# A change to a kernel

A Trainium2 kernel in Tile. Each change is traced through the code before it is run; then its result is given, and at the end why.

## The inputs

From the reference program:

~~~python
D_MODEL = 1024
BATCH = 1
SEQ = 512
DEPTH = 1
DEC_BATCH = 1
DEC_SEQ = 32
PAST_LEN = 256
CHUNK = 64
HEAD_DIM = 64
A_HEADS = D_MODEL // HEAD_DIM
A_KV_HEADS = A_HEADS // 4
A_GROUP = A_HEADS // A_KV_HEADS
A_WINDOW = 128
A_PREV = A_WINDOW // CHUNK
B_HEADS = D_MODEL // HEAD_DIM
B_PREV = 8
B_REACH = B_PREV * CHUNK
REL_CLIP = 128
N_REL = 2 * REL_CLIP + 1
D_FF = 2816
CONV_W = 3
EPS = 1e-6
NEG_INF = -1e30
A_Q = A_HEADS * HEAD_DIM
A_KV = A_KV_HEADS * HEAD_DIM
B_W = B_HEADS * HEAD_DIM
N_IN = A_Q + 2 * A_KV + 3 * B_W + 2 * D_MODEL
SPLITS = (A_Q, A_Q + A_KV, A_Q + 2 * A_KV, A_Q + 2 * A_KV + B_W,
          A_Q + 2 * A_KV + 2 * B_W, A_Q + 2 * A_KV + 3 * B_W,
          A_Q + 2 * A_KV + 3 * B_W + D_MODEL)
kernel_name = 'hybrid_swa_sink_chunkband_convffn_step'
_drawn_inputs = setup_inputs
def setup_inputs(seed: int = 0) -> dict:
    key = jax.random.key(seed)
    ks = jax.random.split(key, 22)
    nrm = lambda k, shape, scale: scale * jax.random.normal(k, shape, jnp.float32)
    wa, wb = min(A_WINDOW, PAST_LEN), min(B_REACH, PAST_LEN)
    return {
        'x_prompt': nrm(ks[0], (BATCH, SEQ, D_MODEL), 1.0),
        'x_sample': nrm(ks[1], (DEC_BATCH, DEC_SEQ, D_MODEL), 1.0),
        'cache_a_k': nrm(ks[2], (DEPTH, DEC_BATCH, wa, A_KV_HEADS, HEAD_DIM), 1.0),
        'cache_a_v': nrm(ks[3], (DEPTH, DEC_BATCH, wa, A_KV_HEADS, HEAD_DIM), 1.0),
        'cache_b_k': nrm(ks[4], (DEPTH, DEC_BATCH, wb, B_HEADS, HEAD_DIM), 1.0),
        'cache_b_v': nrm(ks[5], (DEPTH, DEC_BATCH, wb, B_HEADS, HEAD_DIM), 1.0),
        'cache_ffn_conv': nrm(ks[6], (DEPTH, DEC_BATCH, CONV_W - 1, 2 * D_FF), 1.0),
        'norm1_g': 1.0 + nrm(ks[7], (DEPTH, D_MODEL), 0.02),
        'w_in': nrm(ks[8], (DEPTH, D_MODEL, N_IN), D_MODEL ** -0.5),
        'b_gate': nrm(ks[9], (DEPTH, 2 * D_MODEL), 0.02),
        'qn_a_g': 1.0 + nrm(ks[10], (DEPTH, HEAD_DIM), 0.02),
        'kn_a_g': 1.0 + nrm(ks[11], (DEPTH, HEAD_DIM), 0.02),
        'qn_b_g': 1.0 + nrm(ks[12], (DEPTH, HEAD_DIM), 0.02),
        'kn_b_g': 1.0 + nrm(ks[13], (DEPTH, HEAD_DIM), 0.02),
        'sinks_a': nrm(ks[14], (DEPTH, A_HEADS), 0.5),
        'rel_bias_b': nrm(ks[15], (DEPTH, N_REL, B_HEADS), 0.1),
        'w_out': nrm(ks[16], (DEPTH, D_MODEL, D_MODEL), D_MODEL ** -0.5),
        'norm2_g': 1.0 + nrm(ks[17], (DEPTH, D_MODEL), 0.02),
        'w_up': nrm(ks[18], (DEPTH, D_MODEL, 2 * D_FF), D_MODEL ** -0.5),
        'conv_w': nrm(ks[19], (DEPTH, CONV_W, 2 * D_FF), CONV_W ** -0.5),
        'conv_b': nrm(ks[20], (DEPTH, 2 * D_FF), 0.02),
        'w_down': nrm(ks[21], (DEPTH, D_FF, D_MODEL), D_FF ** -0.5),
    }
def setup_inputs(seed=0):
    import zlib
    import numpy as np
    out = dict(_drawn_inputs(seed))
    spreads = {}
    factors = {'norm1_g': 2.822,
     'b_gate': 8.0,
     'qn_a_g': 8.0,
     'kn_a_g': 2.754,
     'qn_b_g': 8.0,
     'kn_b_g': 2.8,
     'sinks_a': 34.472,
     'rel_bias_b': 8.0,
     'norm2_g': 2.814,
     'conv_b': 3.672,
     'cache_a_v': 7.834}
    for name, (base, spread) in spreads.items():
        noise = np.random.default_rng([zlib.crc32(name.encode()), seed]).standard_normal(out[name].shape)
        drawn = base * np.exp(spread * noise) if base else spread * noise
        out[name] = __import__('jax').numpy.asarray(drawn.astype(out[name].dtype))
    for name, factor in factors.items():
        out[name] = (out[name] * factor).astype(out[name].dtype)
    return out
~~~

## The kernel

This version passes the check below. Parts that the changes do not touch are left out, as marked.

~~~python
import heapq
from contextlib import ExitStack, nullcontext
import numpy as np
import concourse.bass as bass
import concourse.tile as tile
from concourse import mybir
F32 = mybir.dt.float32
F32R = mybir.dt.float32r
AF = mybir.ActivationFunctionType
ALU = mybir.AluOpType
PSUM = bass.MemoryType.PSUM
D = 1024
NP = 512
NS = 32
T = NP + NS
HALVES = ((0, 272), (272, 272))
KC = D // 128
HEADS = 16
KV = 4
CA = 128
CB = 256
FF = 2816
UT = 2 * FF // 128
GT = FF // 128
PAIRS = 8
REST = GT - 2 * PAIRS
EARLY = 5
UNITS = PAIRS // 2
H = T // 2
EPS = 1e-6
NEG = -1e30
A_BLK = 80
B_BLK = 96
LN_EXP = "natural_log_exp_and_others"
QA, KA, VA, QB, KB, VB, GA, GB = 0, 8, 10, 12, 20, 28, 36, 44
_names = (("n2", 8), ("bg", 16), ("qk", 4), ("sink", 16), ("sink_s", 4),
          ("cw0", UT), ("cw1", UT), ("cw2", UT), ("cb", UT), ("cc", 2 * UT))
COL, _o = {}, 0
for _n, _w in _names:
    COL[_n] = (_o, _o + _w)
    _o += _w
NCOLS = _o
A_T = [(0, 0, 128, 128)] + [(128 + 256 * (t - 1), 128 * (t - 1), 256, 0) for t in range(1, 4)]
B_OFF = [0, 128, 384, 768]
LAT_FIRST, LAT_ROW = 9.15, 0.35
LAT_SQ, LAT_NORM, LAT_DMA = 2.9, 6.89, 3.63
LAT_Z, LAT_SOFT, LAT_PT = 6.55, 9.34, 4.75
LAT_SOFT_S, LAT_PTS = 8.46, 1.1
PACE_A, PACE_B, PACE_S = 7.09, 5.87, 1.44
WARM = 7
START = "x0a w0 x0b x1 w1 x2 w0 x3 w1 x4 x5 x6 x7"
FIRST = 3
RESCALE = 8
GATES_B = (1, 2, 12, 12)
SOONER = 300
LATER = -300
class Stream:
    def __init__(self, nc):
        self.nc = nc
        self.clock, self.seq, self.next = 0.0, 0, 0.0
        self.tasks, self.heads = [], []
        self.live = {}
    def matmul(self, out, lhsT, rhs, **kw):
        n = 1
        for d in rhs.shape[1:]:
            n *= d
        self.clock += max(n / 2350, 0.108)
        return self.nc.tensor.matmul(out, lhsT=lhsT, rhs=rhs, **kw)
    def transpose(self, out, src, ident):
        self.clock += 0.109
        return self.nc.tensor.transpose(out, src, ident)
    def run(self, gen):
        for wait in gen:
            heapq.heappush(self.tasks, (self.clock + wait, self.seq, gen))
            self.seq += 1
            break
    def queue(self, fetch, start, needs, pace, ahead=0):
        self.heads.insert(len(self.heads) - ahead, [fetch, start, needs, None, pace])
        self.prefetch()
    def reserve(self, name, n, limit):
        while self.live.get(name, 0) + n > limit:
            self.idle()
        self.live[name] = self.live.get(name, 0) + n
    def release(self, name, n):
        self.live[name] -= n
    def prefetch(self):
        for h in self.heads[:2]:
            if h[0] is not None:
                h[3] = h[0]()
                h[0] = None
    def ready(self, now):
        if not self.heads or self.clock < self.next:
            return False
        return all(n and n[0] <= now for n in self.heads[0][2])
    def step(self):
        if self.tasks and self.tasks[0][0] <= self.clock:
            self.run(heapq.heappop(self.tasks)[2])
        elif self.ready(self.clock):
            _, start, _, loaded, pace = self.heads.pop(0)
            self.next = self.clock + pace
            self.run(start(loaded))
            self.prefetch()
    def idle(self):
        before = len(self.tasks), len(self.heads), self.seq
        self.step()
        if before == (len(self.tasks), len(self.heads), self.seq):
            self.clock += 0.1
    def flush(self):
        while self.tasks or self.heads:
            self.idle()
def body(ctx, tc, a, o):
    nc = tc.nc
    pe = Stream(nc)
    mm, transpose = pe.matmul, pe.transpose
    act = nc.scalar.activation
    V, G = nc.vector, nc.gpsimd
    rr = lambda t: t.bitcast(F32)
    const = ctx.enter_context(tc.tile_pool(name="const", bufs=1))
    wp = ctx.enter_context(tc.tile_pool(name="wp", bufs=2))
    xp = ctx.enter_context(tc.tile_pool(name="xp", bufs=1))
    psd = ctx.enter_context(tc.tile_pool(name="psd", bufs=3, space=PSUM))
    psa = ctx.enter_context(tc.tile_pool(name="psa", bufs=5, space=PSUM))
    n1 = const.tile([128, 8], F32, name="n1")
    nc.scalar.preload_act_table_set(LN_EXP)
    def bank(pool):
        return pool.tile([128, 512], F32, name="ps")
    loads = {}
    def load(out, src, kind="x"):
        with tc.issue_after(loads[kind].ins) if kind in loads else nullcontext():
            loads[kind] = nc.sync.dma_start(out=out, in_=src)
    plan = []
    for u in range(13):
        for g in range(4):
            if GATES_B[g] == u:
                plan += [GB + 2 * g, GB + 2 * g + 1]
        if u < 4:
            if u % 2 == 0:
                plan += [KA + u // 2, VA + u // 2]
            plan += [QA + 2 * u, QA + 2 * u + 1, GA + 2 * u, GA + 2 * u + 1]
        elif u < 12:
            plan += [QB + u - 4, KB + u - 4, VB + u - 4]
    sources = [a["w_in"][m] for m in plan] + [a["w_out"][m] for m in range(8)]
    ffn = len(sources)
    gate_order = list(range(2 * PAIRS, GT)) + [j + e * PAIRS for j in range(PAIRS) for e in range(2)]
    for i in gate_order:
        sources += [a["w_up"][i], a["w_up"][GT + i]]
    sources += [a["w_down"][m] for m in range(KC * REST // 8)]
    W = {}
    state = {"prepped": 0, "used": 0}
    def prep(n):
        raw = wp.tile([128, 1024], F32, name="w_raw", bufs=2)
        hi = wp.tile([128, 1024], F32R, name="w_hi")
        lo = wp.tile([128, 1024], F32R, name="w_lo")
        W[n] = (hi, lo)
        cuts = (0, 256, 1024) if n < 2 else (0, 1024)
        for c in map(slice, cuts, cuts[1:]):
            load(raw[:, c], sources[n][:, c])
            if n < ffn:
                G.tensor_scalar(hi[:, c], raw[:, c], 1.0, 1.0, ALU.mult, ALU.mult)
            else:
                nc.scalar.copy(hi[:, c], raw[:, c])
            V.tensor_tensor(lo[:, c], raw[:, c], rr(hi)[:, c], ALU.subtract)
            yield
    def prep_next():
        with tc.high_priority(LATER):
            for _ in prep(state["prepped"]):
                pass
        state["prepped"] += 1
    def weights():
        n = state["used"]
        state["used"] += 1
        while state["prepped"] < min(n + 3, len(sources)):
            prep_next()
        return W.pop(n)
    def triple(ps, w, k, c0, cn, first, last):
        ks = slice(128 * k, 128 * k + 128)
        xs, xl = (x[:, c0:c0 + cn] for x in moving[k])
        mm(ps[:, :cn], lhsT=w[0][:, ks], rhs=xs, start=first, stop=False)
        mm(ps[:, :cn], lhsT=w[0][:, ks], rhs=xl, start=False, stop=False)
        mm(ps[:, :cn], lhsT=w[1][:, ks], rhs=xs, start=False, stop=last)
    assert FIRST + 2 <= RESCALE
    moving = [None] * KC
    early, norm_done, scaled = [], [], []
    def dense(evac, pool=None):
        if not norm_done:
            return dense_first(evac)
        if early:
            pool = psa
            early.clear()
        w = weights()
        for s, (c0, cn) in enumerate(HALVES):
            ps = bank(pool or psd)
            for k in range(KC):
                triple(ps, w, k, c0, cn, k == 0, k == KC - 1)
                if k == KC - 1:
                    evac(s, c0, cn, ps[:, :cn])
                if xt:
                    rescale(state["used"], s, k)
                pe.step()
    def rescale(n, s, k):
        if n == RESCALE - 1 and k % 2 == 0:
            j = 4 * s + k // 2
            with tc.issue_after(state["left"].ins):
                V.tensor_tensor(xt[j], xt[j], rstd, ALU.mult)
        half = HALVES[0] if (n, s) == (RESCALE, 1) else HALVES[1] if (n, s) == (RESCALE + 1, 0) else None
        if half:
            c = slice(half[0], half[0] + half[1])
            row_split(k, xt[k][:, c], "n1", *(t[:, c] for t in moving[k]))
            if k == KC - 1:
                scaled.append(n)
                if n > RESCALE:
                    xt.clear()
    def interleaved(halves, ks):
        for k in ks:
            for ps, w, s in halves:
                triple(ps, w, k, *HALVES[s], k == 0, k == KC - 1)
                pe.step()
# ... lines 218 to 227 left out
        for i, (ps, _, s) in enumerate(halves):
            c0, cn = HALVES[s]
            early[i // 2][0](s, c0, cn, ps[:, :cn])
    def leave(z, ps, c0, cn):
        if not scaled:
            state["left"] = V.tensor_tensor(z, ps, rstd[:, c0:c0 + cn], ALU.mult)
            return state["left"]
        return nc.scalar.copy(z, ps)
    cols = const.tile([128, NCOLS], F32, name="cols")
    def col(name, i):
        return n1[:, i:i + 1] if name == "n1" else cols[:, COL[name][0] + i:COL[name][0] + i + 1]
    ident = const.tile([128, 128], F32, name="ident")
    ones = const.tile([128, 128], F32R, name="ones")
    V.memset(rr(ones), 1.0 / D)
    bdiag = const.tile([128, 128], F32R, name="bdiag")
# ... lines 243 to 245 left out
    eps = const.tile([128, 1], F32, name="eps")
    V.memset(eps, EPS)
    gains = const.tile([128, 4], F32, name="gains")
    qk0 = COL["qk"][0]
    def newton(st, cn, pool):
        y = pool.tile([128, 272], F32, name="t_y")[:, :cn]
        act(y, st, AF.Ln, bias=eps)
        act(y, y, AF.Exp, scale=-0.5)
        b = pool.tile([128, 272], F32, name="t_b")[:, :cn]
        act(b, y, AF.Square)
        V.scalar_tensor_tensor(b, st, eps, b, ALU.add, ALU.mult)
        return b, y
    def row_split(k, x, gname, h=None, l=None):
        if h is None:
            h = xp.tile([128, T], F32R, name=f"xh{k}")
            l = xp.tile([128, T], F32R, name=f"xl{k}")
        act(h, x, AF.Identity, scale=col(gname, k))
        V.scalar_tensor_tensor(l, x, col(gname, k), rr(h), ALU.mult, ALU.subtract)
        return h, l
    class RowNorm:
        def __init__(self, slots, tmp):
            self.slots, self.tmp, self.n, self.sums = slots, tmp, 0, []
            self.r = xp.tile([128, T], F32, name="rstd")
        def row(self, x, e):
            q = self.slots.tile([128, T], F32, name="s")
# ... lines 271 to 282 left out
        def finish(self):
            yield LAT_FIRST if xt else LAT_ROW
            with tc.high_priority(SOONER):
                for c0, cn in HALVES:
                    st = bank(psa)[:, :cn]
                    mm(st, lhsT=rr(ones), rhs=self.sum[:, c0:c0 + cn], start=True, stop=True)
                    rs = self.r[:, c0:c0 + cn]
                    b, y = newton(st, cn, self.tmp)
                    V.scalar_tensor_tensor(rs, b, -3.0, y, ALU.add, ALU.mult)
                    V.tensor_scalar(rs, rs, -0.5, 1.0, ALU.mult, ALU.mult)
            norm_done.append(True)
    mix = ctx.enter_context(ExitStack())
    sp = mix.enter_context(tc.tile_pool(name="sp", bufs=19, side="right"))
    att = ctx.enter_context(ExitStack())
    ap = att.enter_context(tc.tile_pool(name="ap", bufs=2))
    slot = lambda dt=F32: sp.tile([128, T], dt, name="s")
# ... lines 299 to 301 left out
        mm(warm, lhsT=zeros[:, :128], rhs=zeros[:, :512], start=i == 0, stop=i == WARM - 1)
# ... lines 303 to 305 left out
    for step in START.split():
# ... lines 307 to 309 left out
        else:
            c = {"": slice(0, T), "a": slice(0, HALVES[0][1]), "b": slice(HALVES[0][1], T)}[step[2:]]
            load(xt[n][:, c], a["x"][n][:, c])
            if c.start == 0:
                moving[n] = [xp.tile([128, T], F32R, name=f"x{p}{n}") for p in "hl"]
# ... lines 315 to 326 left out
    def head_norm(gi, write):
        def task(s, c0, cn, ps):
            z = ap.tile([128, 272], F32, name="z", bufs=4)[:, :cn]
            sq = ap.tile([128, 272], F32, name="t_sq", bufs=2)[:, :cn]
            sqh = ap.tile([128, 272], F32R, name="t_sqh")[:, :cn]
            sql = ap.tile([128, 272], F32R, name="t_sql")[:, :cn]
# ... lines 333 to 345 left out
            zn = ap.tile([128, 272], F32, name="zn")[:, :cn]
# ... lines 347 to 349 left out
        def evac(s, c0, cn, ps):
            pe.run(task(s, c0, cn, ps))
        return evac
    def split(dst_hi, dst_lo, src, e=V):
        nc.scalar.copy(dst_hi, src)
        e.tensor_tensor(dst_lo, src, rr(dst_hi), ALU.subtract)
    def dup(t, own, other):
        nc.sync.dma_start(out=rr(t)[other], in_=rr(t)[own])
    def pair_rows():
        return ((0, slice(0, 64), slice(64, 128)), (1, slice(64, 128), slice(0, 64)))
    def load_q(stacks, sample, ready):
        def write(s, c0, cn, zn):
            n = min(cn, NP - c0)
            for hh, own, other in pair_rows():
                q = stacks[hh]
                nc.scalar.copy(q[own, c0:c0 + n], zn[own, :n])
                V.tensor_tensor(q[other, c0:c0 + n], zn[own, :n], rr(q)[own, c0:c0 + n], ALU.subtract)
            if s == 1:
                sample(zn[:, NP - c0:NP - c0 + NS])
                ready.append(pe.clock + LAT_NORM)
        return write
# ... lines 371 to 386 left out
        def evac(s, c0, cn, ps):
            leave(z[:, c0:c0 + cn], ps, c0, cn)
            if s == 1:
                pe.run(task())
        return evac
    def softmax(p, tiles, mx, sinkcol):
        n = len(tiles)
        nm = ap.tile([128, 4], F32, name="nm", bufs=3)[:, :n]
        V.tensor_scalar(nm, mx, -1.0, 1.0, ALU.mult, ALU.mult)
        sm = ap.tile([128, 4], F32, name="sm", bufs=4)[:, :n]
        for t, sl in enumerate(tiles):
            act(p[:, sl], p[:, sl], AF.Exp, bias=nm[:, t:t + 1], accum_out=sm[:, t:t + 1])
        if sinkcol is not None:
            es = ap.tile([128, 4], F32, name="es", bufs=3)[:, :n]
            act(es, nm, AF.Exp, bias=sinkcol)
            V.tensor_tensor(sm, sm, es, ALU.add)
        rc = ap.tile([128, 4], F32, name="rc", bufs=3)[:, :n]
        V.reciprocal(rc, sm)
        for t, sl in enumerate(tiles):
            G.tensor_scalar(p[:, sl], p[:, sl], rc[:, t:t + 1], 1.0, ALU.mult, ALU.mult)
    def scores(out, lhs, rhs, bias, floor, mx):
        ps = bank(psa)
        n = len(lhs)
        for i in range(n):
            mm(ps[:, :rhs[i].shape[1]], lhsT=lhs[i], rhs=rhs[i], start=i == 0, stop=i == n - 1)
        ps = ps[:, :out.shape[1]]
        V.tensor_tensor_reduce(out=out, in0=ps, in1=bias, op0=ALU.add, op1=ALU.max, scale=1.0,
                               scalar=floor, accum_out=mx)
    def transposed(p, blocks, n):
        ps = bank(psa)
        for src, dst in blocks:
            transpose(ps[:, dst:dst + 128], p[:, src:src + 128], ident)
        h = ap.tile([128, 512], F32R, name="pt_h", bufs=3)
        l = ap.tile([128, 512], F32R, name="pt_l", bufs=3)
        nc.scalar.copy(h[:, :n], ps[:, :n])
        V.tensor_tensor(l[:, :n], ps[:, :n], rr(h)[:, :n], ALU.subtract)
        return h, l
    def fold(po, dst, hh, n):
        own, other = ((slice(0, 64), slice(64, 128)), (slice(64, 128), slice(0, 64)))[hh]
        t = ap.tile([128, 512], F32, name="t_o", bufs=2)
        nc.scalar.copy(t[own, :n], po[other])
        V.tensor_tensor(dst[own], po[own], t[own, :n], ALU.add)
    def fetch(name, i, cols, src):
        t = ap.tile([128, cols], F32, name=name)
        v = t[:, :src.shape[1]]
        load(v, src, "bias")
        return v
    def attend_prompt(q, kh, kl, bias, floor, sinkcol, geo, groups, vt, hh, dst, dh, scored, done):
        p = ap.tile([128, 1280], F32, name="p")
        mx = ap.tile([128, 4], F32, name="mx", bufs=4)
        tiles = []
        for t, (pc, k0, n, bc) in enumerate(geo):
# ... lines 439 to 447 left out
        for blocks, n, _ in groups:
# ... lines 449 to 453 left out
        for (h, l), (_, _, prods) in zip(pts, groups):
# ... lines 455 to 462 left out
    def attend_sample(lhs, rhs, bias, floor, sinkcol, nb, rows, pv, dst, scored, done):
        n = nb * rows
        p = ap.tile([128, 288], F32, name="p_s", bufs=1)[:, :n]
        mx = ap.tile([128, 1], F32, name="mx_s")
# ... lines 467 to 471 left out
        ps = bank(psa)[:rows, :nb * 128]
        for b in range(nb):
            transpose(ps[:, 128 * b:128 * b + 128], p[:, rows * b:rows * b + rows], ident)
        pt = ap.tile([128, 3, 128], F32, name="pts", bufs=2)[:rows, :nb]
# ... lines 476 to 496 left out
    def after(x, y):
        tc.add_manual_dep(x.ins, y.ins.name,
                          mybir.DependencyInfo(mybir.DependencyClass.Sync, mybir.DependencyReason.DATA),
                          reason="batch")
    def gates(base, ids, done):
        zs, evs = [], []
        for i in ids:
            z = slot()
            def evac(s, c0, cn, ps, z=z):
                evs.append(leave(z[:, c0:c0 + cn], ps, c0, cn))
# ... lines 507 to 516 left out
    class Join:
        def __init__(self, n, fn):
            self.n, self.fn, self.zs = n, fn, None
        def gate(self, zs):
            self.zs = zs
            self.one()
        def one(self):
            self.n -= 1
            if self.n == 0:
                self.fn(self.zs)
    def load_ka(t):
        pe.reserve("k", 4, 8)
        pe.reserve("ks", 2, 2)
        kh = [ap.tile([128, NP], F32R, name="k", bufs=8) for _ in range(2)]
        kl = [ap.tile([128, NP], F32R, name="k", bufs=8) for _ in range(2)]
        sh = [ap.tile([128, 288], F32R, name="ks_hi")[:, :NS + CA] for _ in range(2)]
        sl = [ap.tile([128, 288], F32R, name="ks_lo")[:, :NS + CA] for _ in range(2)]
        raw = ap.tile([128, CB], F32, name="c_k", bufs=1)[:, :CA]
# ... lines 535 to 553 left out
    def load_va(t):
        pe.reserve("v", 2, 4)
        pe.reserve("vs", 2, 6)
        vt = ap.tile([128, 4, 2, 2, 64], F32R, name="v")
        vs = ap.tile([128, 3, 128], F32, name="v_s", bufs=3)[:A_BLK, :2]
        ready = []
        dense(load_v(vt, vs, a["ca_v"][t], o["va"][t], NP - CA, ready))
        return vt, vs, ready
    joins = [Join(4, None) for _ in range(KC)]
    def gates_b(g):
        def done(zs):
            for u in range(2):
                joins[2 * g + u].gate(zs[u])
        gates(8, (2 * g, 2 * g + 1), done)
    def gates_at(u):
        for g in range(4):
            if GATES_B[g] == u:
                gates_b(g)
    def group_a(j, ka, va):
        half = j % 2
        kh, kl, vt, vs = ka[0][half], ka[1][half], va[0], va[1]
        qsam = ap.tile([128, 4, NS], F32R, name="q_sa")
        oa = [slot() for _ in range(2)]
        def join(gz):
            for u in range(2):
                G.tensor_tensor(gz[u], gz[u], oa[u], ALU.mult)
                gate_part[2 * j + u] = gz[u]
        both = Join(6, join)
# ... lines 582 to 584 left out
        def scored():
            pe.release("q", 1)
            kuse.one()
        def finished():
            vuse.one()
            both.one()
        def finished_s():
            pe.release("vs", 1)
            both.one()
        for u in range(2):
            pe.reserve("q", 2, 5)
            st2 = [ap.tile([128, NP], F32R, name="q", bufs=5) for _ in range(2)]
            ready = []
            qready.append(ready)
            def sample(zn, u=u):
                for hh, own, other in pair_rows():
                    h = 2 * u + hh
                    nc.scalar.copy(qsam[own, h], zn[own])
                    V.tensor_tensor(qsam[other, h], zn[own], rr(qsam)[own, h], ALU.subtract)
            for hh in range(2):
                h = 4 * j + 2 * u + hh
                def start(bias, u=u, hh=hh, st2=st2, h=h):
                    sc = col("sink", h)
                    return attend_prompt(st2[hh], kh, kl, bias, sc, sc, a_geo, a_groups, vt, half,
                                         oa[u], hh, scored, finished)
                pe.queue(lambda h=h: fetch("bias", h, 512, a["alibi"][h]), start, (ready, ka[2], va[2]), PACE_A)
            dense(head_norm(0, load_q(st2, sample, ready)))
        def pv(po, pt):
            for hh, own, _ in pair_rows():
                for b in range(2):
                    mm(po[own], lhsT=vs[:, b, 64 * half:64 * half + 64],
                       rhs=pt[:, b].rearrange("p (u h q) -> p u h q", u=2, h=2)[:, :, hh, :],
                       start=b == 0, stop=b == 1, skip_group_check=True)
# ... lines 618 to 630 left out
    qs_hi = [const.tile([128, 128], F32R, name=f"qs_hi{i}") for i in range(4)]
    qs_lo = [const.tile([128, 128], F32R, name=f"qs_lo{i}") for i in range(4)]
    for x in qs_hi + qs_lo:
        V.memset(rr(x), 0.0)
    def pair_b(i, ob, one):
# ... lines 636 to 638 left out
        st2 = [ap.tile([128, NP], F32R, name="q", bufs=5) for _ in range(2)]
        qr, kr, vr = [], [], []
        def sample(zn):
            for hh, own, _ in pair_rows():
                c = 64 * (i % 2) + 32 * hh
                split(qs_hi[u][own, c:c + NS], qs_lo[u][own, c:c + NS], zn[own])
# ... lines 645 to 647 left out
        kh = [ap.tile([128, NP], F32R, name="k", bufs=8) for _ in range(2)]
        kl = [ap.tile([128, NP], F32R, name="k", bufs=8) for _ in range(2)]
        ks_hi = ap.tile([128, 288], F32R, name="ks_hi")
        ks_lo = ap.tile([128, 288], F32R, name="ks_lo")
        raw = ap.tile([128, CB], F32, name="c_k", bufs=1)
# ... lines 653 to 669 left out
        vt = ap.tile([128, 4, 2, 2, 64], F32R, name="v")
        vs = ap.tile([128, 3, 128], F32, name="v_s", bufs=3)[:B_BLK]
        def scored():
            pe.release("q", 1)
            pe.release("k", 2)
        def finished():
            pe.release("v", 1)
            one()
        for hh in range(2):
            def start(bias, hh=hh):
                return attend_prompt(st2[hh], kh[hh], kl[hh], bias, -3.0e38, None, b_geo, b_groups, vt, hh,
                                     ob, hh, scored, finished)
# ... lines 682 to 684 left out
    def group_b(g):
        obs = [slot(), slot()]
        def join(i, u):
            def run(z):
                (G if i < 6 else V).tensor_tensor(z, z, obs[u], ALU.mult)
                V.tensor_tensor(z, z, gate_part[i], ALU.add)
                h, l = slot(F32R), slot(F32R)
                split(h, l, z)
                mixed[i] = (h, l)
            return run
        for u in range(2):
            joins[2 * g + u].fn = join(2 * g + u, u)
        def scored_s():
            pe.release("ks", 2)
            pe.release("qs", 2)
        def finished_s():
            pe.release("vs", 4)
            for u in range(2):
                joins[2 * g + u].one()
        pairs = []
# ... lines 705 to 708 left out
        def pv(po, pt):
            for u in range(2):
                for hh, own, _ in pair_rows():
                    h = 2 * u + hh
                    for b in range(3):
                        mm(po[own, u], lhsT=pairs[u][0][:, b, own], rhs=pt[:, b, NS * h:NS * h + NS],
                           start=b == 0, stop=b == 2, skip_group_check=True)
        lhs, rhs = [], []
        for u in range(2):
            v = (2 * g + u) % 4
            lhs += [qs_hi[v], qs_hi[v], qs_lo[v]]
            rhs += [pairs[u][1], pairs[u][2], pairs[u][1]]
        pe.queue(lambda: fetch("bias_s", g, 288, a["rel_s"][g]),
                 lambda bias: attend_sample(lhs, rhs, bias, -3.0e38, None, 3, B_BLK, pv,
                                            obs, scored_s, finished_s),
                 pairs[1][3], PACE_S, 2)
    for g in range(4):
        group_b(g)
    gates_at(12)
    lag = 2
    w0, w1 = weights(), weights()
    halves = [(bank(psd), w0, 0), (bank(psd), w0, 1), (bank(psd), w1, 0), (bank(psa), w1, 1)]
    for k in range(KC):
        while mixed[k] is None:
            pe.idle()
        moving[k] = mixed[k]
        interleaved(halves[:2], (k,))
        if k >= lag:
# ... lines 737 to 741 left out
    fp = att.enter_context(tc.tile_pool(name="fp", bufs=50, reuse_waits="tile"))
    ft = att.enter_context(tc.tile_pool(name="ft", bufs=1, reuse_waits="tile"))
    x1 = [fp.tile([128, T], F32, name="s") for _ in range(KC)]
    for m in range(KC):
        load(x1[m], a["x"][m])
    norm = RowNorm(fp, ft)
    rstd2 = norm.r
    rows = [None] * KC
    def residual(m):
        def evac(s, c0, cn, ps):
            xs = x1[m][:, c0:c0 + cn]
            V.tensor_tensor(xs, ps, xs, ALU.add)
            if s == 1:
                rows[m] = row_split(m, x1[m], "n2")
                norm.row(x1[m], lambda k, n: V)
        return evac
    for i, (ps, _, s) in enumerate(halves):
        c0, cn = HALVES[s]
        residual(i // 2)(s, c0, cn, ps[:, :cn])
    for m in range(2, KC):
        dense(residual(m))
    moving[:] = rows
    norm_done.clear()
    mix.close()
    gp = mix.enter_context(tc.tile_pool(name="gp", bufs=19, side="right", reuse_waits="tile"))
    us = [ft.tile([128, T + 2], F32, name=f"u{i}") for i in range(2)]
    for u in us:
        V.memset(u[:, 0:2], 0.0)
    state_u = ft.tile([128, UT, 4], F32, name="state_u")
    gated = []
    carry = ft.tile([128, UT, 2], F32, name="carry")
    per = lambda name: cols[:, slice(*COL[name])]
    state_c = per("cc").rearrange("p (m r) -> p m r", r=2)
    t = ft.tile([128, UT], F32, name="t_c")
    late_g = lambda *x: tc.keep_in_program_order(G.tensor_tensor(*x))
    for r in range(2):
        late_g(carry[:, :, r], per("cw0"), state_c[:, :, r], ALU.mult)
        late_g(carry[:, :, r], carry[:, :, r], per("cb"), ALU.add)
    late_g(t, per("cw1"), state_c[:, :, 1], ALU.mult)
    late_g(carry[:, :, 0], carry[:, :, 0], t, ALU.add)
    def conv(m, n, done):
        u = us[n % 2]
        def evac(s, c0, cn, ps):
            V.tensor_tensor(u[:, 2 + c0:2 + c0 + cn], ps, rstd2[:, c0:c0 + cn], ALU.mult)
            if s == 0:
                return
            G.tensor_scalar(state_u[:, m, 0:2], u[:, NP:NP + 2], 1.0, 1.0, ALU.mult, ALU.mult)
            G.tensor_scalar(state_u[:, m, 2:4], u[:, T:T + 2], 1.0, 1.0, ALU.mult, ALU.mult)
            c = fp.tile([128, T], F32, name="s")
            act(c, u[:, 0:T], AF.Identity, scale=col("cw0", m), bias=col("cb", m))
            V.scalar_tensor_tensor(c, u[:, 1:T + 1], col("cw1", m), c, ALU.mult, ALU.add)
            G.tensor_scalar(c[:, NP:NP + 1], carry[:, m, 0:1], 1.0, 1.0, ALU.mult, ALU.mult)
            G.tensor_scalar(c[:, NP + 1:NP + 2], u[:, NP + 2:NP + 3], col("cw1", m), carry[:, m, 1:2],
                            ALU.mult, ALU.add)
            V.scalar_tensor_tensor(c, u[:, 2:T + 2], col("cw2", m), c, ALU.mult, ALU.add)
            done(c)
        dense(evac, psa if n % 2 else psd)
    rest, pairs = [], []
    homes = [gp] * 19 + [fp] * (7 * EARLY + 2 * REST - 19) + [f"x{p}{k}" for k in range(KC) for p in "hl"]
    def home():
        h = homes.pop(0) if homes else fp
        return xp.tile([128, T], F32R, name=h) if isinstance(h, str) else h.tile([128, T], F32R, name="s")
    def make_pair(v1, v2):
        b11, b12, b21, b22 = (v[:, c:c + H] for v in (v1, v2) for c in (0, H))
        t13, t24 = (fp.tile([128, T], F32, name="s") for _ in range(2))
        first, *wide = home(), (home(), home()), (home(), home()), (home(), home())
        nc.scalar.copy(first[:, :H], b11)
        V.tensor_tensor(first[:, H:], b11, rr(first)[:, :H], ALU.subtract)
        split(*wide[0], v2)
        V.tensor_tensor(t13[:, :H], b11, b12, ALU.subtract)
        V.tensor_tensor(t13[:, H:], b12, b22, ALU.subtract)
        split(*wide[1], t13)
        V.tensor_tensor(t24[:, :H], b22, t13[:, :H], ALU.add)
        V.tensor_tensor(t24[:, H:], b21, t24[:, :H], ALU.subtract)
        split(*wide[2], t24)
        ops = {"b11": (first[:, :H], first[:, H:])}
        for names, hl in zip((("b21", "b22"), ("t1", "t3"), ("t2", "t4")), wide):
            for e, name in enumerate(names):
                ops[name] = tuple(x[:, e * H:e * H + H] for x in hl)
        pairs.append(ops)
    late = []
    for n, i in enumerate(gate_order):
        part = []
        def value(c, part=part):
            act(c, c, AF.Gelu)
            part.append(c)
        def gate(c, part=part, n=n):
            v = part[0]
            V.tensor_tensor(v, v, c, ALU.mult)
            if n < REST:
                h, l = home(), home()
                split(h, l, v)
                rest.append((h, l))
                return
            late.append(v)
            if n % 2 and len(pairs) < EARLY:
                make_pair(*late)
                late.clear()
        conv(i, 2 * n, value)
        conv(GT + i, 2 * n + 1, gate)
    nc.sync.dma_start(out=o["conv"], in_=state_u)
    for j in range(0, len(late), 2):
        make_pair(late[j], late[j + 1])
    def sums():
        for n in range(KC // 2 * UNITS):
            raw = wp.tile([128, 1024], F32, name="w_raw", bufs=2)
            load(raw, a["w_pair"][n])
            wc, wd, wa, wb = (raw[:, 256 * e:256 * e + 256] for e in range(4))
            s13, s24 = (fp.tile([128, 2, 256], F32, name="s") for _ in range(2))
            s1, s3, s2, s4 = s13[:, 0], s13[:, 1], s24[:, 0], s24[:, 1]
            V.tensor_tensor(s13, raw[:, 256:768].rearrange("p (e c) -> p e c", e=2),
                            wc.unsqueeze(1).to_broadcast([128, 2, 256]), ALU.add)
            V.tensor_tensor(s2, s1, wa, ALU.add)
            V.tensor_tensor(s4, s2, wb, ALU.add)
            for x in (wa, s2, s3, s1, wb, wd, s4):
                w = fp.tile([128, 2, 256], F32R, name="s")
                nc.scalar.copy(w[:, 0], x)
                V.tensor_tensor(w[:, 1], x, rr(w)[:, 0], ALU.subtract)
                ready.append(w)
                yield
    ready = []
    making = sums()
    def operand(n, ahead=10):
        while len(ready) <= n + ahead:
            with tc.high_priority(LATER):
                if next(making, 0) == 0:
                    break
        return ready[n]
    held = {}
    def block(n):
        if n // 8 not in held:
            held[n // 8] = weights()
        hi, lo = held[n // 8]
        ks = slice(128 * (n % 8), 128 * (n % 8) + 128)
        return hi[:, ks], lo[:, ks]
    for m in range(KC):
        ps = [bank(psa if m % 2 else psd) for _ in HALVES]
        for k in range(REST):
            for s, (c0, cn) in enumerate(HALVES):
                hi, lo = block(m * REST + k)
                gh, gl = (x[:, c0:c0 + cn] for x in rest[k])
                mm(ps[s][:, :cn], lhsT=hi, rhs=gh, start=k == 0, stop=False)
                mm(ps[s][:, :cn], lhsT=hi, rhs=gl, start=False, stop=False)
                mm(ps[s][:, :cn], lhsT=lo, rhs=gh, start=False, stop=k == REST - 1)
        for s, (c0, cn) in enumerate(HALVES):
            V.tensor_tensor(x1[m][:, c0:c0 + cn], ps[s][:, :cn], x1[m][:, c0:c0 + cn], ALU.add)
        if m == KC - 2:
            operand(0)
    FACTORS = ("b11", "t2", "t3", "t1", "b21", "t4", "b22")
    nbank, nprod = 0, 0
    for m in range(0, KC, 2):
        (y11, y12), (y21, y22) = ((x[:, :H], x[:, H:]) for x in x1[m:m + 2])
        ps = []
        for _ in FACTORS:
            ps.append(bank(psd if nbank % 8 < 3 else psa)[:, :H])
            nbank += 1
        p1 = ft.tile([128, 272], F32, name="t_y")
        v2 = ft.tile([128, 272], F32, name="t_b")
        v3 = ft.tile([128, 272], F32, name="t_v")
        def leave(e):
            add, sub = ALU.add, ALU.subtract
            tt = V.tensor_tensor
            if e == 0:
                nc.scalar.copy(p1, ps[0])
                G.tensor_tensor(y11, y11, p1, add)
            elif e == 1:
                tt(v2, ps[1], p1, sub)
                tt(y12, y12, v2, sub)
            elif e == 2:
                tt(v3, ps[2], v2, add)
                tt(y22, y22, v3, add)
                G.tensor_tensor(y21, y21, v3, add)
            elif e == 3:
                tt(y22, y22, ps[3], sub)
                tt(y12, ps[3], y12, add)
                store(1, 1)
            else:
                y, r, h = ((y11, 0, 0), (y21, 1, 0), (y12, 0, 1))[e - 4]
                tt(y, ps[e], y, add)
                store(r, h)
        def store(r, h):
            nc.sync.dma_start(out=o["y"][m + r, :, h * H:h * H + H], in_=x1[m + r][:, h * H:h * H + H])
        for u in range(UNITS):
            for e, name in enumerate(FACTORS):
                w = operand(nprod)
                nprod += 1
                for j in range(2):
                    xh, xl = pairs[2 * u + j][name]
                    ks = slice(128 * j, 128 * j + 128)
                    first, last = (u, j) == (0, 0), (u, j) == (UNITS - 1, 1)
                    mm(ps[e], lhsT=w[:, 0, ks], rhs=xh, start=first, stop=False)
                    mm(ps[e], lhsT=w[:, 0, ks], rhs=xl, start=False, stop=False)
                    mm(ps[e], lhsT=w[:, 1, ks], rhs=xh, start=False, stop=last)
                if u == UNITS - 1:
                    leave(e)
def _tiles(w):
    k, m = w.shape
    return np.ascontiguousarray(
        w.reshape(k // 128, 128, m // 128, 128).transpose(2, 1, 0, 3).reshape(m // 128, 128, k))
def _layout(i):
    f = {n: np.asarray(v) for n, v in i.items()}
    r = {}
    x = np.zeros((T, D), np.float32)
    x[:NP] = f["x_prompt"][0]
    x[NP:] = f["x_sample"][0]
    r["x"] = np.ascontiguousarray(x.T).reshape(KC, 128, T)
    r["w_in"] = _tiles(f["w_in"][0])
    r["w_out"] = _tiles(f["w_out"][0])
    r["w_up"] = _tiles(f["w_up"][0])
    wd = _tiles(f["w_down"][0]).reshape(KC, 128, GT, 128)
    tail = wd[:, :, 2 * PAIRS:].transpose(0, 2, 1, 3)
    r["w_down"] = np.ascontiguousarray(
        tail.reshape(KC * REST // 8, 8, 128, 128).transpose(0, 2, 1, 3).reshape(-1, 128, 1024))
    pair = wd[:, :, :2 * PAIRS].reshape(KC // 2, 2, 128, 2, UNITS, 2, 128)
    r["w_pair"] = np.ascontiguousarray(
        pair[:, ::-1].transpose(0, 4, 2, 1, 3, 5, 6).reshape(KC // 2 * UNITS, 128, 1024))
    c = np.zeros((128, NCOLS), np.float32)
    def put(name, v):
        c[:, COL[name][0]:COL[name][1]] = v
    r["n1"] = np.ascontiguousarray(f["norm1_g"][0].reshape(8, 128).T)
    put("n2", f["norm2_g"][0].reshape(8, 128).T)
    put("bg", f["b_gate"][0].reshape(16, 128).T)
    for n, name in enumerate(("qn_a_g", "qn_b_g", "kn_a_g", "kn_b_g")):
        c[0:64, COL["qk"][0] + n] = f[name][0]
        c[64:128, COL["qk"][0] + n] = f[name][0]
# ... lines 967 to 970 left out
    for t in range(3):
        put(f"cw{t}", f["conv_w"][0, t].reshape(UT, 128).T)
    put("cb", f["conv_b"][0].reshape(UT, 128).T)
    put("cc", f["cache_ffn_conv"][0, 0].reshape(2, UT, 128).transpose(2, 1, 0).reshape(128, 2 * UT))
    r["cols"] = c
    r["ident"] = np.eye(128, dtype=np.float32)
    r["ca_k"] = np.ascontiguousarray(f["cache_a_k"][0, 0].reshape(CA, 2, 128).transpose(1, 2, 0))
    r["cb_k"] = np.ascontiguousarray(f["cache_b_k"][0, 0].reshape(CB, 8, 128).transpose(1, 2, 0))
    va = np.zeros((2 * A_BLK, 256), np.float32)
    va[NS:] = f["cache_a_v"][0, 0].reshape(CA, 256)
    r["ca_v"] = np.ascontiguousarray(va.reshape(2, A_BLK, 2, 128).transpose(2, 1, 0, 3))
    vb = np.zeros((3 * B_BLK, 1024), np.float32)
    vb[NS:] = f["cache_b_v"][0, 0].reshape(CB, 1024)
    r["cb_v"] = np.ascontiguousarray(vb.reshape(3, B_BLK, 8, 128).transpose(2, 1, 0, 3))
    slopes = np.float32(2.0) ** (np.float32(-8.0) * np.arange(1, HEADS + 1, dtype=np.float32) / np.float32(HEADS))
    q = np.arange(128)[:, None]
# ... lines 987 to 993 left out
    als = -slopes[:, None, None] * np.abs(dist).astype(np.float32)[None]
    r["alibi_s"] = np.ascontiguousarray(als.reshape(KV, 128, CA + NS)).astype(np.float32)
    table = f["rel_bias_b"][0]
    k = np.arange(512)[None, :]
    idx = np.clip(q + 384 - k, -128, 128) + 128
    rel = np.ascontiguousarray(table[idx].transpose(2, 0, 1))
    rel[:, (q < 64) & (k >= 448)] = NEG
    r["rel"] = rel
    pos_b = np.concatenate([np.arange(CB, CB + NS), np.arange(CB)])
    idx = np.clip(np.arange(NS)[:, None] + CB - pos_b[None, :], -128, 128) + 128
    r["rel_s"] = np.ascontiguousarray(table[idx].transpose(2, 0, 1)).reshape(4, 128, CB + NS)
    return r
_OUTS = {"y": (KC, 128, T), "ka": (2, 128, CA + NS), "va": (2, 128, CA + NS),
         "kb": (8, 128, T), "vb": (8, 128, T), "conv": (128, UT, 4)}
def kernel(**inputs):
    import concourse.bacc as bacc
    from concourse.bass_utils import run_bass_kernel_spmd
    nc = bacc.Bacc("TRN2", target_bir_lowering=False, num_devices=1, dynamic_dma_scratch_size=1024)
    arrays, a, o = {}, {}, {}
    for name, v in _layout(inputs).items():
        arrays[f"in_{name}"] = v
        a[name] = nc.dram_tensor(f"in_{name}", v.shape, mybir.dt.from_np(v.dtype), kind="ExternalInput").ap()
    for name, shape in _OUTS.items():
        o[name] = nc.dram_tensor(f"out_{name}", shape, F32, kind="ExternalOutput").ap()
# ... lines 1018 to 1021 left out
    def tokens(t, c0, c1, shape):
        return np.ascontiguousarray(t[:, :, c0:c1].transpose(2, 0, 1)).reshape(shape)
    conv = out["conv"].transpose(2, 1, 0).reshape(4, 2 * FF)
# ... lines 1025 to 1039 left out
~~~

## The check

Each version is built for the chip and then run in the instruction-level simulator with its race detector on. The run must end, and the outputs must be finite and agree with the reference within bounds. A version can fail by a data race, a semaphore race, a deadlock, NaN or inf, wrong values, a read of memory that it has not written, or a refusal by the build. The simulator fills memory that was never written with NaN and refuses most reads of bytes that still belong to an earlier tile. Tile gives a tile its slot at its first write; tiles of one tag take their slots in the order in which the code first writes them, while other ready work may be reordered; a deadlock over slots is found when the kernel is built.

## Change 1, to the kernel above

~~~diff
--- before.py
+++ after.py
@@ -24,9 +24,13 @@
 GT = FF // 128
 PAIRS = 8
 REST = GT - 2 * PAIRS
-EARLY = 5
 UNITS = PAIRS // 2
 H = T // 2
+SHARED = (7, 9, 11, 13, 15, 17)
+AHEAD_UP = 4
+TAKE = {17: 6, 18: 1, 19: 1, 20: 1, 21: 1}
+HOMES = lambda g, f: [f] * 3 + [g] * 7 + [f] * 7 + [g] * 6 + [f] * 1 + [g] * 6
+RESCALE2 = 6
 EPS = 1e-6
 NEG = -1e30
 A_BLK = 80
@@ -142,8 +146,9 @@
     sources = [a["w_in"][m] for m in plan] + [a["w_out"][m] for m in range(8)]
     ffn = len(sources)
     gate_order = list(range(2 * PAIRS, GT)) + [j + e * PAIRS for j in range(PAIRS) for e in range(2)]
-    for i in gate_order:
-        sources += [a["w_up"][i], a["w_up"][GT + i]]
+    for n, i in enumerate(gate_order):
+        if n not in SHARED:
+            sources += [a["w_up"][i], a["w_up"][GT + i]]
     sources += [a["w_down"][m] for m in range(KC * REST // 8)]
     W = {}
     state = {"prepped": 0, "used": 0}
@@ -779,25 +784,123 @@
         late_g(carry[:, :, r], carry[:, :, r], per("cb"), ALU.add)
     late_g(t, per("cw1"), state_c[:, :, 1], ALU.mult)
     late_g(carry[:, :, 0], carry[:, :, 0], t, ALU.add)
-    def conv(m, n, done):
+    def conv_end(m, u, done, own):
+        G.tensor_scalar(state_u[:, m, 0:2], u[:, NP:NP + 2], 1.0, 1.0, ALU.mult, ALU.mult)
+        G.tensor_scalar(state_u[:, m, 2:4], u[:, T:T + 2], 1.0, 1.0, ALU.mult, ALU.mult)
+        c = own.tile([128, T], F32, name="s")
+        act(c, u[:, 0:T], AF.Identity, scale=col("cw0", m), bias=col("cb", m))
+        V.scalar_tensor_tensor(c, u[:, 1:T + 1], col("cw1", m), c, ALU.mult, ALU.add)
+        G.tensor_scalar(c[:, NP:NP + 1], carry[:, m, 0:1], 1.0, 1.0, ALU.mult, ALU.mult)
+        G.tensor_scalar(c[:, NP + 1:NP + 2], u[:, NP + 2:NP + 3], col("cw1", m), carry[:, m, 1:2],
+                        ALU.mult, ALU.add)
+        V.scalar_tensor_tensor(c, u[:, 2:T + 2], col("cw2", m), c, ALU.mult, ALU.add)
+        done(c)
+    def conv(m, n, done, own):
         u = us[n % 2]
         def evac(s, c0, cn, ps):
-            V.tensor_tensor(u[:, 2 + c0:2 + c0 + cn], ps, rstd2[:, c0:c0 + cn], ALU.mult)
-            if s == 0:
-                return
-            G.tensor_scalar(state_u[:, m, 0:2], u[:, NP:NP + 2], 1.0, 1.0, ALU.mult, ALU.mult)
-            G.tensor_scalar(state_u[:, m, 2:4], u[:, T:T + 2], 1.0, 1.0, ALU.mult, ALU.mult)
-            c = fp.tile([128, T], F32, name="s")
-            act(c, u[:, 0:T], AF.Identity, scale=col("cw0", m), bias=col("cb", m))
-            V.scalar_tensor_tensor(c, u[:, 1:T + 1], col("cw1", m), c, ALU.mult, ALU.add)
-            G.tensor_scalar(c[:, NP:NP + 1], carry[:, m, 0:1], 1.0, 1.0, ALU.mult, ALU.mult)
-            G.tensor_scalar(c[:, NP + 1:NP + 2], u[:, NP + 2:NP + 3], col("cw1", m), carry[:, m, 1:2],
-                            ALU.mult, ALU.add)
-            V.scalar_tensor_tensor(c, u[:, 2:T + 2], col("cw2", m), c, ALU.mult, ALU.add)
-            done(c)
+            if n < RESCALE2:
+                V.tensor_tensor(u[:, 2 + c0:2 + c0 + cn], ps, rstd2[:, c0:c0 + cn], ALU.mult)
+            else:
+                nc.scalar.copy(u[:, 2 + c0:2 + c0 + cn], ps)
+            if s == 1:
+                conv_end(m, u, done, own)
         dense(evac, psa if n % 2 else psd)
+    scaled_x, plain, forms = [], [], []
+    def with_norm(k):
+        x = fp.tile([128, T], F32, name="s")
+        V.scalar_tensor_tensor(x, x1[k], col("n2", k), rstd2, ALU.mult, ALU.mult)
+        h, l = (fp.tile([128, T], F32R, name="s") for _ in range(2))
+        split(h, l, x)
+        scaled_x.append(x)
+        plain.append((h, l))
+    def sums_of(v1, v2, t13, t24):
+        b11, b12, b21, b22 = (v[:, c:c + H] for v in (v1, v2) for c in (0, H))
+        V.tensor_tensor(t13[:, :H], b11, b12, ALU.subtract)
+        V.tensor_tensor(t13[:, H:], b12, b22, ALU.subtract)
+        V.tensor_tensor(t24[:, :H], b22, t13[:, :H], ALU.add)
+        V.tensor_tensor(t24[:, H:], b21, t24[:, :H], ALU.subtract)
+    def form(j):
+        t13, t24 = (fp.tile([128, T], F32, name="s") for _ in range(2))
+        sums_of(scaled_x[2 * j], scaled_x[2 * j + 1], t13, t24)
+        ops = {}
+        for e, (names, t) in enumerate(((("t1", "t3"), t13), (("t2", "t4"), t24))):
+            h, l = (xp.tile([128, T], F32R, name=f"x{p}{2 * j + e}") for p in "hl")
+            split(h, l, t)
+            for i, name in enumerate(names):
+                ops[name] = tuple(x[:, i * H:i * H + H] for x in (h, l))
+        for e, names in enumerate((("b11", "b12"), ("b21", "b22"))):
+            for i, name in enumerate(names):
+                ops[name] = tuple(x[:, i * H:i * H + H] for x in plain[2 * j + e])
+        forms.append(ops)
+    def sums_up():
+        for n in range(len(SHARED)):
+            wc, wd, wa, wb = (fp.tile([128, T], F32, name="s")[:, :512] for _ in range(4))
+            for e, w in enumerate((wc, wd, wa, wb)):
+                load(w, a["w_shared"][n, :, 512 * e:512 * e + 512])
+            s1, s2, s3, s4 = (fp.tile([128, T], F32, name="s")[:, :512] for _ in range(4))
+            def both(x):
+                h, l = (fp.tile([128, T], F32R, name="s")[:, :512] for _ in range(2))
+                split(h, l, x)
+                ready_up.append((h, l))
+            both(wa)
+            yield
+            V.tensor_tensor(s1, wc, wd, ALU.add)
+            V.tensor_tensor(s2, s1, wa, ALU.add)
+            both(s2)
+            yield
+            both(s1)
+            yield
+            V.tensor_tensor(s3, wc, wa, ALU.add)
+            both(s3)
+            yield
+            both(wb)
+            yield
+            V.tensor_tensor(s4, s2, wb, ALU.add)
+            both(s4)
+            yield
+            both(wd)
+            yield
+    ready_up, used_up = [], []
+    making_up = sums_up()
+    def ahead_up(n):
+        while len(ready_up) < len(used_up) + n:
+            with tc.high_priority(LATER):
+                if next(making_up, 0) == 0:
+                    break
+    def shared(m1, m2, nth, done1, done2, own):
+        pool = psa if nth % 2 else psd
+        ba, bb, bc = (bank(pool)[:, :H] for _ in range(3))
+        p0, q1, e = (ft.tile([128, 272], F32, name=x) for x in ("t_y", "t_b", "t_v"))
+        (y11, y12), (y21, y22) = ((u[:, 2:2 + H], u[:, 2 + H:2 + T]) for u in us)
+        tt = V.tensor_tensor
+        def product(ps, name, first):
+            ahead_up(AHEAD_UP)
+            h, l = ready_up[len(used_up)]
+            used_up.append(name)
+            for j in range(KC // 2):
+                ks = slice(128 * j, 128 * j + 128)
+                xh, xl = forms[j][name]
+                mm(ps, lhsT=h[:, ks], rhs=xh, start=first and j == 0, stop=False, skip_group_check=True)
+                mm(ps, lhsT=h[:, ks], rhs=xl, start=False, stop=False, skip_group_check=True)
+                mm(ps, lhsT=l[:, ks], rhs=xh, start=False, stop=j == KC // 2 - 1, skip_group_check=True)
+        product(bb, "b11", True)
+        nc.scalar.copy(p0, bb)
+        product(ba, "t2", True)
+        nc.scalar.copy(q1, ba)
+        product(bb, "t1", False)
+        nc.scalar.copy(e, bb)
+        product(ba, "t3", False)
+        tt(y22, ba, e, ALU.subtract)
+        product(bc, "b21", True)
+        tt(y11, bc, p0, ALU.add)
+        product(bb, "b22", False)
+        tt(y12, bb, q1, ALU.subtract)
+        conv_end(m1, us[0], done1, own)
+        product(ba, "t4", False)
+        tt(y21, ba, p0, ALU.subtract)
+        conv_end(m2, us[1], done2, fp)
     rest, pairs = [], []
-    homes = [gp] * 19 + [fp] * (7 * EARLY + 2 * REST - 19) + [f"x{p}{k}" for k in range(KC) for p in "hl"]
+    homes = [f"x{p}{k}" for k in range(KC) for p in "hl"] + HOMES(gp, fp)
     def home():
         h = homes.pop(0) if homes else fp
         return xp.tile([128, T], F32R, name=h) if isinstance(h, str) else h.tile([128, T], F32R, name="s")
@@ -808,40 +911,60 @@
         nc.scalar.copy(first[:, :H], b11)
         V.tensor_tensor(first[:, H:], b11, rr(first)[:, :H], ALU.subtract)
         split(*wide[0], v2)
-        V.tensor_tensor(t13[:, :H], b11, b12, ALU.subtract)
-        V.tensor_tensor(t13[:, H:], b12, b22, ALU.subtract)
+        sums_of(v1, v2, t13, t24)
         split(*wide[1], t13)
-        V.tensor_tensor(t24[:, :H], b22, t13[:, :H], ALU.add)
-        V.tensor_tensor(t24[:, H:], b21, t24[:, :H], ALU.subtract)
         split(*wide[2], t24)
         ops = {"b11": (first[:, :H], first[:, H:])}
         for names, hl in zip((("b21", "b22"), ("t1", "t3"), ("t2", "t4")), wide):
             for e, name in enumerate(names):
                 ops[name] = tuple(x[:, e * H:e * H + H] for x in hl)
         pairs.append(ops)
-    late = []
+    gated, made = [], [0]
+    def take(n):
+        for _ in range(n):
+            j = made[0]
+            if j < REST:
+                if j >= len(gated):
+                    return
+                h, l = home(), home()
+                split(h, l, gated[j])
+                rest.append((h, l))
+            else:
+                j = REST + 2 * (j - REST)
+                if j + 1 >= len(gated):
+                    return
+                make_pair(gated[j], gated[j + 1])
+            made[0] += 1
+    tile_no = 0
     for n, i in enumerate(gate_order):
         part = []
+        own = gp if n <= max(SHARED) else fp
         def value(c, part=part):
             act(c, c, AF.Gelu)
             part.append(c)
-        def gate(c, part=part, n=n):
+        def gate(c, part=part):
             v = part[0]
             V.tensor_tensor(v, v, c, ALU.mult)
-            if n < REST:
-                h, l = home(), home()
-                split(h, l, v)
-                rest.append((h, l))
-                return
-            late.append(v)
-            if n % 2 and len(pairs) < EARLY:
-                make_pair(*late)
-                late.clear()
-        conv(i, 2 * n, value)
-        conv(GT + i, 2 * n + 1, gate)
+            gated.append(v)
+        if n in SHARED:
+            shared(i, GT + i, SHARED.index(n), value, gate, own)
+        else:
+            for e, (m, done) in enumerate(((i, value), (GT + i, gate))):
+                conv(m, tile_no, done, own if e == 0 else fp)
+                if 1 <= tile_no <= 4:
+                    with_norm(2 * tile_no - 2)
+                    with_norm(2 * tile_no - 1)
+                if tile_no == RESCALE2 - 1:
+                    moving[:] = plain
+                if RESCALE2 <= tile_no < RESCALE2 + 4:
+                    form(tile_no - RESCALE2)
+                if tile_no >= RESCALE2 + 4 and len(used_up) < 7 * len(SHARED):
+                    ahead_up(AHEAD_UP)
+                tile_no += 1
+        if n >= max(SHARED):
+            take(TAKE.get(n, 1))
     nc.sync.dma_start(out=o["conv"], in_=state_u)
-    for j in range(0, len(late), 2):
-        make_pair(late[j], late[j + 1])
+    take(GT)
     def sums():
         for n in range(KC // 2 * UNITS):
             raw = wp.tile([128, 1024], F32, name="w_raw", bufs=2)
@@ -948,6 +1071,10 @@
     r["w_in"] = _tiles(f["w_in"][0])
     r["w_out"] = _tiles(f["w_out"][0])
     r["w_up"] = _tiles(f["w_up"][0])
+    up = r["w_up"].reshape(2, GT, 128, KC // 2, 2, 128)
+    order = list(range(2 * PAIRS, GT)) + [j + e * PAIRS for j in range(PAIRS) for e in range(2)]
+    r["w_shared"] = np.ascontiguousarray(
+        up[::-1][:, [order[n] for n in SHARED]].transpose(1, 2, 0, 4, 3, 5).reshape(len(SHARED), 128, 2048))
     wd = _tiles(f["w_down"][0]).reshape(KC, 128, GT, 128)
     tail = wd[:, :, 2 * PAIRS:].transpose(0, 2, 1, 3)
     r["w_down"] = np.ascontiguousarray(
~~~

### Trace

1. The hunks, in order.
 - Constants: `EARLY` goes; `SHARED`, `AHEAD_UP = 4`, `TAKE`, `HOMES` and `RESCALE2 = 6` arrive.
 - `sources`: `w_up` tiles of n in `SHARED` are dropped.
 - `conv` is split into `conv_end` and `conv`, with a pool `own` for the value tile.
 - `with_norm`, `form`: tag "s" of `fp` and tags `xh0..xl7` of `xp`.
 - `sums_up`, `ahead_up`: weights and sums in `fp` "s".
 - `shared`: seven products in three PSUM banks, written into `us[0]`, `us[1]`.
 - `homes`: 16 `xp` names, then 30 entries of `gp`/`fp`.
 - `make_pair` uses `sums_of`; `take` replaces `late`.
 - Gate loop: value tiles in `gp` for n <= 17.
 - `_layout`: new `w_shared`.

2. Does `w_shared` match its reader? `w_up` is (44, 128, 1024), reshaped to (2, 22, 128, 4, 2, 128). After `up[::-1]` and the transpose the axes are (n, row, half, parity, j, column). The quarters of 512 are therefore gate/even, gate/odd, value/even, value/odd, which are `wc, wd, wa, wb`. Column block `128 * j` holds k tile 2j or 2j+1, and `forms[j]` holds the same rows. The order expression equals `gate_order`. It closes.

3. Is the algebra right? t1 = b11-b12, t3 = b12-b22, t2 = b22+t1, t4 = b21-t2; s1 = c+d, s2 = s1+a, s3 = c+a, s4 = s2+b. The generator yields a, s2, s1, s3, b, s4, d. The products ask for b11, t2, t1, t3, b21, b22, t4, which pair correctly.
 - y22 = s2t2+s3t3-ab11-s1t1 = c·b12+d·b22.
 - y12 = ab11+s1t1+s4b22-s2t2 = a·b12+b·b22.
 - y21 = s2t2+s3t3+d·t4-ab11 = c·b11+d·b21.
 - y11 = b·b21+ab11.
 All four are right.

4. Do the PSUM groups survive? `bb`, `ba`, `bc` are separate banks from `bank(pool)`. Only the first product in each has `start=True`. The later ones find the written bits set and add. The Trainium skill's PSUM page says ScalarE and VectorE accesses leave those bits alone, and that a synchronised read of a partial sum is allowed. Tile orders `nc.scalar.copy(p0, bb)` before the next matmul into `bb`. Three banks fit `psd` (3) and `psa` (5). Each `tt` has one PSUM input and GpSimd gets none.

5. Is normalisation switched once? `with_norm` runs for rows 0..7 at tiles 1..4. `moving[:] = plain` comes after tile 5, and tile 6 is the first with `n >= RESCALE2`, copying without `rstd2`. That agrees. `with_norm` at tile 1 needs `rstd2` written by then. That depends on `dense_first`, which is left out; no guess is made.

6. Are the `xp` names free for `form`? `form` runs at tiles 6..9, and the old rows are last read at tile 5. The names are taken again by `home()` from n = 17, after the last `shared`. Both orders close.

7. Does `fp` (50 slots) hold during the shared part? Live are `x1` 8 and `plain` 16. `scaled_x` adds 8 until the forms are made. Up to four prepared operand pairs take 8 slots and the raw weights and sums take about 6. After the forms that is 24+14 plus a temporary c, about 39. It fits. `next(making_up, 0)` gives None per yield and 0 at exhaustion, so the loops end.

8. Does `gp` (19 slots) hold? `own = gp if n <= max(SHARED) else fp` puts the value tiles of n = 0..17 there, 18 in all. The gated result stays in `part[0]`, which is that tile. The first take is after n = 17.
 - n = 17, `take(6)`: gated 0..5 use 12 `xp` homes. `gp` falls to 12 (gated 6..17).
 - n = 18, pair 0 (6, 7): homes are 4 `xp`, 3 `fp`. `gp` is 10.
 - n = 19, pair 1 (8, 9): seven `gp` homes. Peak 17, then 15.
 - n = 20, pair 2 (10, 11): seven `fp` homes. `gp` is 13.
 - n = 21, pair 3 (12, 13): six `gp`, one `fp`. Peak 19, then 17: 13 homes and gated 14..17.
 Up to here it fits exactly.

9. Then `take(GT)` makes pair 4 from gated 14, 15. The list still has `[g] * 6`, and its seventh home is the default `fp`. Homes last until the final product loop, so none of the 13 frees. Six more give 19 homes, which leaves no slot for any value. Can reordering help? The first two `gp` homes reach 19. The third is the low part of `split(*wide[0], v2)`. `sums_of` can be moved ahead of it, since `t13` and `t24` are in `fp`, and that releases gated 14. The third home is then written, and gated 15 is released. Now 16 homes and gated 16, 17 make 18; the fourth home makes 19. The fifth, the low part of `split(*wide[1], t13)`, needs a slot held by gated 16 or 17.

10. Can gated 16 or 17 be released first? Their last reads are in pair 5, whose destinations `first`, `wide`, `t13`, `t24` are all `fp` tiles of tag "s". Pair 4 still owes one earlier first write in that tag: `wide[2][1]`. It is written by `V.tensor_tensor(dst_lo, src, rr(dst_hi))`, whose `dst_hi` is the sixth `gp` home. First writes of one tag keep code order, so pair 5 waits for that `fp` tile. That tile waits for the sixth `gp` home, behind the fifth, which waits for pair 5. This is a cycle.

11. Could something else free a `gp` slot or let `fp` run ahead? The `rest` products read only `xp` homes. The final loop, which would release `gp` homes, needs `operand(...)` tiles and pairs 5..7, all later in tag "s" of `fp`. `fp` has room (about 23 live after n = 21), but room does not change the first-write order. Nothing breaks the cycle.

12. Weighing: arithmetic, layout, PSUM groups and `fp` space close. `dense_first` remains unseen for the timing of `rstd2`. The `gp` count is certain on every schedule: 18 homes with two unreleased value tiles against 19 slots. It would be met while the kernel is built, before any run. The forecast is a slot deadlock.

Verdict before the run: it deadlocks (chance of passing: 6 in 100).

### Result

The version deadlocked.

~~~text
DeadlockException: Deadlock detected!
Tile s_11388 (needed by I-11400, InstTensorTensor from kernel.py::360) is waiting for a slot of tag 's' (without tag= or offset=, a tile's tag is its name) of pool 'gp' (bufs=19); all of that tag's slots are held by s_10530, s_10708, s_11052, s_11053, s_11054, s_11055, s_11056, s_11057, s_11058, s_11362, s_11363, s_11364, s_11365, s_11366, s_11367, s_11384, s_11385, s_11386, s_11387.
Tile w_raw_11900 (needed by I-11901, InstDMACopy from kernel.py::134) is waiting for a slot of tag 'w_raw' (without tag= or offset=, a tile's tag is its name) of pool 'wp' (bufs=2); all of that tag's slots are held by w_raw_11770, w_raw_11798.
If the tiles on a line above must be live at the same time, raise bufs= for their tag or give some of them another tag.
  line 1145, in kernel: with tile.TileContext(nc, schedule_with_timeline_sim=True) as tc, ExitStack() as ctx:
~~~

## Trying a fix

Steps 9 and 10 found this fault. `s_11388` is pair 4's fifth `gp` home; the 19 holders are 17 homes plus gated 16 and 17 (`s_10530`, `s_10708`). A repair must postpone the last `[g] * 6` until both values are consumed, so `HOMES` is the place.

~~~diff
--- before.py
+++ after.py
@@ -30,5 +30,5 @@
 AHEAD_UP = 4
 TAKE = {17: 6, 18: 1, 19: 1, 20: 1, 21: 1}
-HOMES = lambda g, f: [f] * 3 + [g] * 7 + [f] * 7 + [g] * 6 + [f] * 1 + [g] * 6
+HOMES = lambda g, f: [f] * 3 + [g] * 7 + [f] * 7 + [g] * 6 + [f] * 15 + [g] * 6
 RESCALE2 = 6
 EPS = 1e-6
~~~

Pairs 4 and 5 now write only `fp` homes and release gated 14 to 17, leaving 13 `gp` homes; pair 6 adds six, exactly 19. In `fp`, the 23 live tiles rise to 39 in pair 5 and 45 in pair 7, then settle at 41 of 50, as in the kernel before the change. The main risk left is the unseen `dense_first` and when `rstd2` is written. Chance of passing: 86 in 100.

The patched version passed the check.

The run confirms that moving the last six `gp` homes to pair 6 removes the deadlock and that no second fault fails the check; the patched version was not run on a chip. The patch cures the fault and gives up no part of the change. That `s_10530` and `s_10708` are gated 16 and 17 is inferred, since the message gives no n. The "must" above is too strong: allocating those two value tiles from `fp` is another possible repair, untested.

## Why change 1 failed

The case turns on the stated Tile rule that tiles of one tag are first written in code order: pair 5 has only `fp` destinations, yet it cannot pass pair 4's unwritten `wide[2][1]`, so a wait in `gp` closes a cycle through `fp`. Before the change, value tiles were in `fp`, and the 19 `gp` homes had all 19 slots to themselves.

On a chip. The build stops while the instructions are being ordered, so no program exists and nothing reaches a chip.

The trace in hindsight. The forecast was right. Step 9 decided it by naming the instruction that would wait, and step 10 supplied the cycle through the `fp` first-write order.

Recounted: 12, 10, 17, 15, 13, 19 and 17 in step 8, four homes admitted in step 9, and 8 + 3 + 7 + 1 + 4 = 23 in `fp` for step 11 all hold.

Step 5 left open when the left-out `dense_first` lets `rstd2` be written. The failing build does not settle that doubt. The patched version, which differs only in `HOMES`, passes the check, and with it the algebra and layout of steps 2 and 3 agree with the reference within bounds.

To carry over. When other tiles join a pool whose slots are also handed out by a fixed list, recount live tiles at each hand-out. Then check that the instruction freeing the next slot does not wait for the blocked one, either through data or through the first-write order of any tag.
